# Two-layer trunk of FFNs, differential attention and retention on 256 tokens

A Trainium2 kernel in Tile, and a series of changes to it. Each change is traced through the code, then its result is given.

The kernel keeps the residual of 256 tokens in two SBUF tiles `h` and passes it through four gated FFNs, one differential attention and one retention block, each preceded by an RMS norm. `Weights` streams weight blocks by DMA into 3 `raw` slots and splits each into float32r parts `hi` and `lo`, 4 of each, so that TensorE forms products from high and low parts. `Flow` is a build-time clock: norms, heads and gates are generators whose instructions are emitted between matmuls when they fall due or are joined. Results pass through 8 PSUM banks, and ScalarE and VectorE evacuate them. Data dependencies, tile slots and semaphores are derived from the order in which the code emits accesses, while ready work may be reordered.

## The inputs

The reference program's inputs, by name, type and shape:

~~~text
x: float32 [1, 256, 1024]
ffn1_norm: float32 [2, 1024]
ffn1_w_in: float32 [2, 1024, 5632]
ffn1_w_out: float32 [2, 2816, 1024]
mix_norm: float32 [2, 1024]
ffn2_norm: float32 [2, 1024]
ffn2_w_in: float32 [2, 1024, 5632]
ffn2_w_out: float32 [2, 2816, 1024]
da_w_in: float32 [1, 1024, 3072]
da_q_gain: float32 [1, 64]
da_k_gain: float32 [1, 64]
da_lambda: float32 [1, 4, 64]
da_subln: float32 [1, 128]
da_w_out: float32 [1, 1024, 1024]
rt_w_in: float32 [1, 1024, 6144]
rt_subln: float32 [1, 4, 512]
rt_w_out: float32 [1, 2048, 1024]
sg_w_in: float32 [0, 1024, 6144]
sg_v_gain: float32 [0, 3072]
sg_w_s: float32 [0, 8, 128, 128]
sg_b_s: float32 [0, 8, 128]
sg_w_out: float32 [0, 3072, 1024]
lr_w_in: float32 [0, 1024, 3072]
lr_conv_w: float32 [0, 4, 1536]
lr_conv_b: float32 [0, 1536]
lr_w_a: float32 [0, 12, 128, 128]
lr_b_a: float32 [0, 1536]
lr_w_x: float32 [0, 12, 128, 128]
lr_b_x: float32 [0, 1536]
lr_lambda: float32 [0, 1536]
lr_w_out: float32 [0, 1536, 1024]
~~~

## The kernel

This version passes the check below.

~~~python
import math
from contextlib import ExitStack
import numpy as np
import concourse.bass as bass
import concourse.tile as tile
from concourse import mybir
from concourse.masks import make_identity
from concourse._compat import with_exitstack
F32 = mybir.dt.float32
F32R = mybir.dt.float32r
AF = mybir.ActivationFunctionType
ALU = mybir.AluOpType
AX = mybir.AxisListType
P = 128
D = 1024
T = 256
NT = T // P
KD = D // P
FF = 2816
EPS = 1e-6
DA_H = 8
DH = 64
RT_H = 4
DV = 512
LAM_INIT = 0.8 - 0.6 * math.exp(0.0)
FAR = 1e30
ROOT_D = 32.0
TAIL = 2
WARM = 36
C_DIST = 0
C_DEC = 384
C_END = C_DEC + RT_H * 384
def constants():
    c = np.zeros((P, C_END), np.float32)
    p = np.arange(P)[:, None]
    k = np.arange(T)[None, :]
    for off, n, q0 in ((0, P, 0), (P, T, P)):
        d = (q0 + p) - k[:, :n]
        c[:, C_DIST + off : C_DIST + off + n] = np.where(d >= 0, d, FAR)
    for h in range(RT_H):
        log_g = math.log(1.0 - 2.0 ** (-5.0 - h))
        d = k - p
        dec = np.where(d >= 0, np.exp(np.maximum(d, 0) * log_g), 0.0) / 16.0
        at = C_DEC + h * 384
        c[:, at : at + T] = dec
        c[:, at + T : at + 384] = dec[:, :P]
    return c
class Flow:
    def __init__(self):
        self.now, self.tasks, self.n = 0.0, [], 0
        self.urgent, self.idle = 0, lambda: None
    def spawn(self, gen):
        task = {"gen": gen, "due": self.now, "done": False, "n": self.n}
        self.n += 1
        self.tasks.append(task)
        self.step(task)
        return task
    def step(self, task):
        try:
            task["due"] = self.now + next(task["gen"])
        except StopIteration:
            task["done"] = True
            self.tasks.remove(task)
    def tick(self, ns):
        self.now += ns
        while due := [t for t in self.tasks if t["due"] <= self.now]:
            self.step(min(due, key=lambda t: (t["due"], t["n"])))
        if not self.urgent:
            self.idle()
    def join(self, *tasks):
        for task in tasks:
            while not task["done"]:
                self.step(task)
class Weights:
    RAW, PARTS, PACE = 3, 4, 1200
    def __init__(self, nc, pool, flow):
        self.nc, self.pool, self.flow = nc, pool, flow
        self.specs, self.raws, self.parts = [], [], []
        self.taken = self.freed = self.next = 0
        self.todo = []
        flow.idle = self.paced
    def add(self, src, shape, pieces):
        self.specs.append((src, shape, pieces))
    def cols(self, w, c0, n, k0=0, nk=KD, pieces=2):
        src = w[k0 * P : (k0 + nk) * P, c0 : c0 + n].rearrange("(k p) c -> p k c", p=P)
        self.add(src, [nk, n], pieces)
    def rows(self, w, k0):
        src = w[k0 * P : (k0 + 2) * P, :].rearrange("(k p) c -> p k c", p=P)
        self.add(src, [2, w.shape[1]], 2)
    def load(self, most=1000):
        while len(self.raws) < min(len(self.specs), len(self.parts) + self.RAW, most):
            i = len(self.raws)
            src, shape, pieces = self.specs[i]
            raw = self.pool.tile([P] + shape, F32, tag="raw", name=f"raw{i}", bufs=self.RAW)
            n = shape[0] // (pieces if pieces > 2 else 1)
            for k in range(0, shape[0], n):
                self.nc.sync.dma_start(raw[:, k : k + n, :], src[:, k : k + n, :])
            self.raws.append(raw)
    def split(self):
        nc = self.nc
        if not self.todo:
            i = len(self.parts)
            if i >= min(len(self.specs), self.freed + self.PARTS):
                return False
            self.load()
            _, shape, pieces = self.specs[i]
            hi = self.pool.tile([P] + shape, F32R, tag="hi", name=f"hi{i}", bufs=self.PARTS)
            lo = self.pool.tile([P] + shape, F32R, tag="lo", name=f"lo{i}", bufs=self.PARTS)
            n = shape[0] // pieces
            self.todo = [(i, slice(k, k + n)) for k in range(0, shape[0], n)]
            self.parts.append((hi, lo))
        i, ks = self.todo.pop(0)
        hi, lo = self.parts[i]
        raw = self.raws[i]
        nc.scalar.copy(hi[:, ks, :], raw[:, ks, :])
        nc.vector.tensor_tensor(lo[:, ks, :], raw[:, ks, :], hi[:, ks, :], ALU.subtract)
        self.next = self.flow.now + self.PACE
        if not self.todo:
            self.raws[i] = None
            self.load()
        return True
    def paced(self):
        if self.flow.now >= self.next:
            self.split()
    def take(self):
        while len(self.parts) <= self.taken or (self.todo and self.todo[0][0] <= self.taken):
            self.split()
        self.taken += 1
        return self.parts[self.taken - 1]
    def free(self, n=1):
        self.freed += n
@with_exitstack
def trunk_kernel(ctx: ExitStack, tc: tile.TileContext, io, out: bass.AP):
    nc = tc.nc
    const = ctx.enter_context(tc.tile_pool(name="const", bufs=1))
    wpool = ctx.enter_context(tc.tile_pool(name="wpool", bufs=4))
    act = ctx.enter_context(tc.tile_pool(name="act", bufs=1))
    blkp = ctx.enter_context(tc.tile_pool(name="blkp", bufs=12))
    work = ctx.enter_context(tc.tile_pool(name="work", bufs=2))
    small = ctx.enter_context(tc.tile_pool(name="small", bufs=4))
    psum = ctx.enter_context(tc.tile_pool(name="psum", bufs=8, space=bass.MemoryType.PSUM))
    flow = Flow()
    wts = Weights(nc, wpool, flow)
    def bank(name):
        return psum.tile([P, 512], F32, tag="ps", name=name)
    def blk(name, dtype, shape):
        return blkp.tile([P] + shape, dtype, tag="blk", name=name)
    h = [act.tile([P, D], F32, tag=f"h{t}", name=f"h{t}") for t in range(NT)]
    def load_x(t):
        for n in range(2):
            ns = slice(n * 512, (n + 1) * 512)
            nc.sync.dma_start(h[t][:, ns], io["x"][0, t * P : (t + 1) * P, ns])
    load_x(0)
    ident = const.tile([P, P], F32, name="ident")
    make_identity(nc, ident)
    half = const.tile([P, 8], F32, name="half")
    nc.vector.memset(half, -0.5)
    def plan_ffn(w_in, w_out):
        for j in range(FF // 256):
            pieces = 2 if wts.specs else 4
            wts.cols(w_in, j * 256, 256, pieces=pieces)
            wts.cols(w_in, FF + j * 256, 256, pieces=pieces)
        for c in range(FF // 256):
            wts.rows(w_out, 2 * c)
    def plan_tokens(w, c0):
        for i in range(2):
            wts.cols(w, c0, 512, 4 * i, 4)
    plan_ffn(io["ffn1_w_in"][0], io["ffn1_w_out"][0])
    w = io["da_w_in"][0]
    for c0 in (0, D, 512, D + 512, 2 * D, 2 * D + 512):
        plan_tokens(w, c0)
    for c in range(KD // 2):
        wts.rows(io["da_w_out"][0], 2 * c)
    plan_ffn(io["ffn2_w_in"][0], io["ffn2_w_out"][0])
    plan_ffn(io["ffn1_w_in"][1], io["ffn1_w_out"][1])
    w = io["rt_w_in"][0]
    for hd in range(RT_H):
        plan_tokens(w, 2 * D + hd * DV)
        wts.cols(w, hd * 256, 256)
        wts.cols(w, D + hd * 256, 256)
        plan_tokens(w, 2 * D + RT_H * DV + hd * DV)
    for c in range(RT_H * DV // 256):
        wts.rows(io["rt_w_out"][0], 2 * c)
    plan_ffn(io["ffn2_w_in"][1], io["ffn2_w_out"][1])
    def mm(ps, lhsT, rhs, start, stop):
        nc.tensor.matmul(ps, lhsT=lhsT, rhs=rhs, start=start, stop=stop)
        flow.tick(7 + rhs.free_size() / 2.4 if lhsT.dtype == F32R else 7 + rhs.free_size() / 0.6)
    xn = [None]
    def mm_tokens(ps, t, part, k0, nk, first, last):
        hi, lo = part
        for k in range(nk):
            xh = xn[0][:, k0 + k, t * P : (t + 1) * P]
            xl = xn[0][:, k0 + k, T + t * P : T + (t + 1) * P]
            mm(ps, xh, hi[:, k, :], first and k == 0, False)
            mm(ps, xl, hi[:, k, :], False, False)
            mm(ps, xh, lo[:, k, :], False, last and k == nk - 1)
    def mm_cols(ps, part, c):
        hi, lo = part
        cs = slice(c * P, (c + 1) * P)
        for k in range(KD):
            both = [
                (ps, hi[:, k, cs], xn[0][:, k, :], k == 0, k == KD - 1),
                (ps[:, :T], lo[:, k, cs], xn[0][:, k, :T], False, False),
            ]
            for args in reversed(both) if k == KD - 1 else both:
                mm(*args)
    def transposes(name, src, n):
        pt = bank(name)
        for j in range(n):
            nc.tensor.transpose(pt[:, j * P : (j + 1) * P], src[:, j * P : (j + 1) * P], ident)
        flow.now += 115 * n
        return pt
    def proj_tokens(each, before=(None, None)):
        ws = [wts.take() for _ in range(2)]
        for t in range(NT):
            if before[t] is not None:
                flow.join(before[t])
            ps = bank(f"pj{flow.n}_{t}")
            for i, part in enumerate(ws):
                mm_tokens(ps, t, part, 4 * i, 4, i == 0, i == 1)
                if t == NT - 1:
                    wts.free()
            each(t, ps)
    def split_to(hi, lo, src):
        nc.scalar.copy(hi, src)
        nc.vector.tensor_tensor(lo, src, hi, ALU.subtract)
    def sum_halves(out_ap, ps, name):
        rest = work.tile([P, T], F32, tag="rest", name=f"rest_{name}")
        nc.scalar.copy(rest, ps[:, T:])
        nc.vector.tensor_tensor(out_ap, ps[:, :T], rest, ALU.add)
    def load_gain(src, scale=1.0, n=D, tag="gain"):
        g = work.tile([P, n], F32, tag=tag, name=f"g{flow.n}_{src.tensor.name}", bufs=1)
        nc.sync.dma_start(g, src.partition_broadcast(P))
        if scale != 1.0:
            nc.vector.tensor_scalar_mul(g, g, scale)
        return g
    ssp = {}
    def square_half(t, n, name):
        if n == 0:
            ssp[t] = small.tile([P, 2], F32, tag=f"ssp{t}", name=f"ssp_{name}{t}", bufs=2)
        junk = work.tile([P, 512], mybir.dt.bfloat16, tag="junk", name=f"junk_{name}{t}{n}", bufs=1)
        nc.scalar.activation(
            junk,
            h[t][:, n * 512 : (n + 1) * 512],
            AF.Square,
            scale=1.0 / ROOT_D,
            accum_out=ssp[t][:, n : n + 1],
        )
    def inv_rms(ss_ap, n, name):
        r = small.tile([P, n], F32, tag=f"r{n}", name=f"r_{name}")
        nc.gpsimd.tensor_tensor(r, ss_ap, half[:, :n], ALU.pow)
        return r
    def new_xn(name):
        return act.tile([P, KD, 2 * T], F32R, tag="xn", name=f"xn_{name}")
    def norm_transpose(t, dst, gain, name):
        v = small.tile([P, 1], F32, tag="ssv", name=f"v_{name}{t}")
        nc.vector.tensor_scalar(v, ssp[t][:, 0:1], ssp[t][:, 1:2], EPS, ALU.add, ALU.add)
        r = inv_rms(v, 1, f"{name}{t}")
        xs = []
        for n in range(2):
            x = work.tile([P, 512], F32, tag="xs", name=f"xs_{name}{t}{n}")
            sl = slice(n * 512, (n + 1) * 512)
            nc.vector.scalar_tensor_tensor(x, h[t][:, sl], r, gain[:, sl], ALU.mult, ALU.mult)
            xs.append(x)
        yield 3200
        for n in range(2):
            pt = transposes(f"pt_{name}{t}{n}", xs[n], 4)
            split_to(
                dst[:, n * 4 : n * 4 + 4, t * P : (t + 1) * P],
                dst[:, n * 4 : n * 4 + 4, T + t * P : T + (t + 1) * P],
                pt.rearrange("p (k c) -> p k c", c=P),
            )
            if n == 0:
                yield 600
        if t == NT - 1:
            flow.urgent -= 1
    def out_proj(nk, src, coef, name, gain, last=False):
        nch = nk // 2
        ys = {}
        def chunk_mms(t, n, c, part):
            hi, lo = part
            for k in range(2):
                kk = 2 * c + k
                ah, al = src(kk)
                ah, al = ah[:, t * P : (t + 1) * P], al[:, t * P : (t + 1) * P]
                ns = slice(n * 512, (n + 1) * 512)
                y = ys[t, n]
                mm(y, ah, hi[:, k, ns], kk == 0, False)
                mm(y, al, hi[:, k, ns], False, False)
                mm(y, ah, lo[:, k, ns], False, kk == nk - 1)
        for t in range(NT):
            for n in range(2):
                ys[t, n] = bank(f"y_{name}{t}{n}")
        for c in range(nch - TAIL):
            part = wts.take()
            for t in range(NT):
                for n in range(2):
                    chunk_mms(t, n, c, part)
            wts.free()
        tails = [wts.take() for _ in range(TAIL)]
        tasks = []
        if not last:
            xn[0] = new_xn(name)
        for t in range(NT):
            for n in range(2):
                if not last and (t, n) == (0, 1):
                    flow.urgent += 1
                for i, part in enumerate(tails):
                    chunk_mms(t, n, nch - TAIL + i, part)
                    if (t, n) == (NT - 1, 1):
                        wts.free()
                ns = slice(n * 512, (n + 1) * 512)
                nc.vector.scalar_tensor_tensor(
                    h[t][:, ns], ys[t, n], coef, h[t][:, ns], ALU.mult, ALU.add
                )
                if last:
                    nc.sync.dma_start(out[0, t * P : (t + 1) * P, ns], h[t][:, ns])
                else:
                    square_half(t, n, name)
            if not last:
                tasks.append(flow.spawn(norm_transpose(t, xn[0], gain, name)))
        return tasks
    def ffn(name, before, next_gain, last=False):
        hT = []
        def gate_tokens(t, ps):
            s = work.tile([P, 256], F32, tag="s", name=f"st_{name}{t}")
            nc.scalar.activation(s, ps[:, :256], AF.Silu)
            g = work.tile([P, 256], F32, tag="hh", name=f"gt_{name}{t}")
            nc.vector.tensor_tensor(g, ps[:, 256:], s, ALU.mult)
            yield 1500
            pt = transposes(f"ptg_{name}{t}", g, 2)
            split_to(
                hT[0][:, :, 0, t * P : (t + 1) * P],
                hT[0][:, :, 1, t * P : (t + 1) * P],
                pt[:, :256].rearrange("p (j c) -> p j c", c=P),
            )
        for j in range(FF // 256):
            hT.append(blk(f"hT_{name}{j}", F32R, [2, 2, T]))
            wa, wb = wts.take(), wts.take()
            if j == 0:
                for t in range(NT):
                    flow.join(before[t])
                    ps = bank(f"ps0_{name}{t}")
                    mm_tokens(ps[:, :256], t, wa, 0, KD, True, True)
                    if t == NT - 1:
                        wts.free()
                    mm_tokens(ps[:, 256:], t, wb, 0, KD, True, True)
                    if t == NT - 1:
                        wts.free()
                    flow.spawn(gate_tokens(t, ps))
                continue
            for c in range(2):
                tag = f"{name}{j}_{c}"
                pa = bank(f"pa_{tag}")
                mm_cols(pa, wa, c)
                if c == 1:
                    wts.free()
                a = work.tile([P, T], F32, tag="a", name=f"a_{tag}")
                sum_halves(a, pa, f"a{tag}")
                s = work.tile([P, T], F32, tag="s", name=f"s_{tag}")
                nc.scalar.activation(s, a, AF.Silu)
                pb = bank(f"pb_{tag}")
                mm_cols(pb, wb, c)
                if c == 1:
                    wts.free()
                b = work.tile([P, T], F32, tag="b", name=f"b_{tag}")
                sum_halves(b, pb, f"b{tag}")
                g = work.tile([P, T], F32, tag="hh", name=f"g_{tag}")
                nc.vector.tensor_tensor(g, s, b, ALU.mult)
                split_to(hT[j][:, c, 0, :], hT[j][:, c, 1, :], g)
        return out_proj(
            FF // P,
            lambda k: (hT[k // 2][:, k % 2, 0, :], hT[k // 2][:, k % 2, 1, :]),
            0.5,
            f"{name}o",
            next_gain,
            last,
        )
    def attention(before, next_gain):
        dist = const.tile([P, 384], F32, name="dist")
        nc.sync.dma_start(dist, io["consts"][:, C_DIST : C_DIST + 384])
        gq = const.tile([P, 1], F32, name="gq")
        gk = const.tile([P, 1], F32, name="gk")
        go = const.tile([P, 1], F32, name="go")
        for m in range(2):
            ms = slice(m * DH, (m + 1) * DH)
            nc.sync.dma_start(gq[ms, :], io["da_q_gain"].rearrange("a d -> d a"))
            nc.sync.dma_start(gk[ms, :], io["da_k_gain"].rearrange("a d -> d a"))
        nc.sync.dma_start(go, io["da_subln"].rearrange("a d -> d a"))
        nc.vector.tensor_scalar_mul(gk, gk, math.sqrt(DH))
        nc.vector.tensor_scalar_mul(go, go, math.sqrt(2 * DH) * (1.0 - LAM_INIT))
        lam = const.tile([P, 4, DH], F32, name="lam")
        nc.sync.dma_start(lam, io["da_lambda"][0].partition_broadcast(P))
        lp = const.tile([P, 2, DH], F32, name="lp")
        nc.vector.tensor_tensor(lp, lam[:, 0::2, :], lam[:, 1::2, :], ALU.mult)
        ls = const.tile([P, 2], F32, name="ls")
        nc.vector.tensor_reduce(ls, lp, AX.X, ALU.add)
        le = const.tile([P, 2], F32, name="le")
        nc.scalar.activation(le, ls, AF.Exp)
        nlam = const.tile([P, 1], F32, name="nlam")
        nc.vector.tensor_scalar(nlam, le[:, 1:2], le[:, 0:1], LAM_INIT, ALU.subtract, ALU.subtract)
        def grouped_norm(ps, ng, dim, name):
            sq = work.tile([P, 512], F32, tag="xs", name=f"sq_{name}")
            nc.scalar.activation(sq, ps, AF.Square)
            ss = small.tile([P, ng], F32, tag=f"ss{ng}", name=f"ss_{name}")
            nc.vector.tensor_reduce(ss, sq.rearrange("p (g d) -> p g d", d=dim), AX.X, ALU.add)
            nc.vector.tensor_scalar_add(ss, ss, dim * EPS)
            r = inv_rms(ss, ng, name)
            yield 3500
            qn = work.tile([P, 512], F32, tag="xs", name=f"qn_{name}")
            nc.vector.tensor_tensor(
                qn.rearrange("p (g d) -> p g d", d=dim),
                ps.rearrange("p (g d) -> p g d", d=dim),
                r.unsqueeze(2).broadcast_to([P, ng, dim]),
                ALU.mult,
            )
            yield 2500
            return transposes(f"ptn_{name}", qn, 4).rearrange("p (j c) -> p j c", c=P)
        def heads_norm(t, ps, dst, gcol, name):
            pt = yield from grouped_norm(ps, 8, DH, name)
            nc.scalar.activation(dst[:, :, t * P : (t + 1) * P], pt, AF.Identity, scale=gcol)
        def proj_heads(gcol, name, before=(None, None)):
            dst = blk(f"T_{name}", F32, [4, T])
            tasks = []
            proj_tokens(
                lambda t, ps: tasks.append(
                    flow.spawn(heads_norm(t, ps, dst, gcol, f"{name}{t}"))
                ),
                before,
            )
            return dst, tasks
        sides = (slice(0, P), slice(P, 384))
        def head(g, hh, qT, kT, need, wait, res):
            yield wait
            flow.join(*need)
            slope = 2.0 ** (-8.0 * (g * 4 + hh + 1) / DA_H)
            z = small.tile([P, 4], F32, tag="z", name=f"z_{g}{hh}")
            ps_ = []
            for m in range(2):
                name = f"{g}{hh}{m}"
                ms = slice(m * DH, (m + 1) * DH)
                ps = bank(f"s_{name}")
                nc.tensor.matmul(
                    ps[:, 0:P], lhsT=qT[ms, hh, 0:P], rhs=kT[ms, hh, 0:P], start=True, stop=True
                )
                nc.tensor.matmul(
                    ps[:, P:384], lhsT=qT[ms, hh, P:T], rhs=kT[ms, hh, :], start=True, stop=True
                )
                flow.now += 650
                sb = work.tile([P, 384], F32, tag="sb", name=f"sb_{name}", bufs=2)
                nc.vector.scalar_tensor_tensor(sb, dist, -slope, ps[:, :384], ALU.mult, ALU.add)
                nm = small.tile([P, 2], F32, tag="nm", name=f"nm_{name}")
                p = work.tile([P, 384], F32, tag=f"p{m}", name=f"p_{name}")
                for t, cs in enumerate(sides):
                    nc.vector.tensor_reduce(nm[:, t : t + 1], sb[:, cs], AX.X, ALU.max, negate=True)
                    nc.scalar.activation(
                        p[:, cs],
                        sb[:, cs],
                        AF.Exp,
                        bias=nm[:, t : t + 1],
                        accum_out=z[:, 2 * m + t : 2 * m + t + 1],
                    )
                ps_.append(p)
            yield 3000
            rz = small.tile([P, 4], F32, tag="rz", name=f"rz_{g}{hh}")
            nc.vector.reciprocal(rz, z)
            nc.vector.tensor_scalar(rz[:, 2:4], rz[:, 2:4], nlam, None, ALU.mult)
            a = work.tile([P, 384], F32, tag="att", name=f"att_{g}{hh}")
            for t, cs in enumerate(sides):
                nc.vector.tensor_scalar(
                    ps_[1][:, cs], ps_[1][:, cs], rz[:, 2 + t : 3 + t], None, ALU.mult
                )
                nc.vector.scalar_tensor_tensor(
                    a[:, cs], ps_[0][:, cs], rz[:, t : t + 1], ps_[1][:, cs], ALU.mult, ALU.add
                )
            yield 3000
            pt = transposes(f"pa_{g}{hh}", a, 3)
            aT = work.tile([P, 384], F32, tag="aT", name=f"aT_{g}{hh}", bufs=4)
            nc.scalar.copy(aT, pt[:, :384])
            res[g, hh] = aT
        aTs, oT = {}, {}
        def values(g, v, need, outs):
            po = [bank(f"po_{g}{t}") for t in range(NT)]
            for hh in range(4):
                flow.join(need[hh])
                if hh == 0:
                    yield 800
                aT = aTs[g, hh]
                hs = slice(hh * P, (hh + 1) * P)
                for t, cs, vt, first, last in (
                    (0, slice(0, P), 0, True, True),
                    (1, slice(P, T), 0, True, False),
                    (1, slice(T, 384), 1, False, True),
                ):
                    nc.tensor.matmul(
                        po[t][:, hs], lhsT=aT[:, cs], rhs=v[:, vt, hs], start=first, stop=last
                    )
                flow.now += 670
                yield 0
            norms = [flow.spawn(values_norm(g, t, po[t], outs)) for t in range(NT)]
            yield 0
            flow.join(*norms)
        def values_norm(g, t, po, outs):
            pt = yield from grouped_norm(po, 4, 2 * DH, f"o{g}{t}")
            for i in range(2):
                hi = outs[i][:, :, 0, t * P : (t + 1) * P]
                lo = outs[i][:, :, 1, t * P : (t + 1) * P]
                s = pt[:, 2 * i : 2 * i + 2, :]
                nc.scalar.activation(hi, s, AF.Identity, scale=go)
                nc.vector.scalar_tensor_tensor(lo, s, go, hi, ALU.mult, ALU.subtract)
        heads = {}
        for g in range(2):
            qT, tq = proj_heads(gq, f"q{g}", before if g == 0 else (None, None))
            kT, tk = proj_heads(gk, f"k{g}")
            heads[g] = [
                flow.spawn(head(g, hh, qT, kT, tq + tk, 6500 + 4500 * hh, aTs)) for hh in range(4)
            ]
        tv = []
        for g in range(2):
            v = blk(f"v_{g}", F32, [NT, 512])
            proj_tokens(lambda t, ps, v=v: nc.scalar.copy(v[:, t, :], ps))
            oT[g] = [blk(f"oT_{g}{i}", F32R, [2, 2, T]) for i in range(2)]
            tv.append(flow.spawn(values(g, v, heads[g], oT[g])))
        def src(k):
            flow.join(tv[k // 4])
            pair = oT[k // 4][k // 2 % 2]
            return pair[:, k % 2, 0, :], pair[:, k % 2, 1, :]
        return out_proj(KD, src, 1.0, "dao", next_gain)
    def retention(before, next_gain):
        mT, done = [], []
        def mix(hd, v, qk, sg, sub, dec, pair):
            yield 1500
            sT = bank(f"sT_{hd}")
            for cs, ks, qs in (
                (slice(0, T), slice(0, P), slice(0, T)),
                (slice(T, 384), slice(P, T), slice(P, T)),
            ):
                for dk in range(2):
                    nc.tensor.matmul(
                        sT[:, cs],
                        lhsT=qk[:, 2 + dk, ks],
                        rhs=qk[:, dk, qs],
                        start=dk == 0,
                        stop=dk == 1,
                    )
            flow.now += 1300
            pT = work.tile([P, 384], F32, tag="att", name=f"pT_{hd}")
            nc.vector.tensor_tensor(pT, sT[:, :384], dec, ALU.mult)
            yield 2500
            po = [bank(f"rpo_{hd}{t}") for t in range(NT)]
            nc.tensor.matmul(po[0], lhsT=pT[:, 0:P], rhs=v[:, 0, :], start=True, stop=True)
            nc.tensor.matmul(po[1], lhsT=pT[:, P:T], rhs=v[:, 0, :], start=True, stop=False)
            nc.tensor.matmul(po[1], lhsT=pT[:, T:384], rhs=v[:, 1, :], start=False, stop=True)
            flow.now += 2600
            rs = []
            for t in range(NT):
                junk = work.tile([P, 512], mybir.dt.bfloat16, tag="junk", name=f"rj_{hd}{t}", bufs=1)
                ss = small.tile([P, 1], F32, tag="ssr", name=f"ssr_{hd}{t}")
                nc.scalar.activation(junk, po[t], AF.Square, accum_out=ss)
                nc.vector.tensor_scalar_add(ss, ss, DV * EPS)
                rs.append(inv_rms(ss, 1, f"rt{hd}{t}"))
            yield from gated(hd, po, rs, sg, pair)
        def gated(hd, po, rs, sg, pair):
            while len(gates[hd]) < NT:
                yield 1000
            ms = []
            for t in range(NT):
                m = work.tile([P, 512], F32, tag="xs", name=f"m_{hd}{t}")
                nc.vector.scalar_tensor_tensor(m, po[t], rs[t], sg[:, t, :], ALU.mult, ALU.mult)
                ms.append(m)
            yield 4000
            for t in range(NT):
                pt = transposes(f"ptm_{hd}{t}", ms[t], 4).rearrange("p (j c) -> p j c", c=P)
                for i in range(2):
                    split_to(
                        pair[i][:, :, 0, t * P : (t + 1) * P],
                        pair[i][:, :, 1, t * P : (t + 1) * P],
                        pt[:, 2 * i : 2 * i + 2, :],
                    )
                yield 0
        gates = {}
        for hd in range(RT_H):
            dec = work.tile([P, 384], F32, tag="dec", name=f"dec_{hd}", bufs=1)
            nc.sync.dma_start(dec, io["consts"][:, C_DEC + hd * 384 : C_DEC + (hd + 1) * 384])
            sub = load_gain(io["rt_subln"][0, hd], math.sqrt(DV), DV, "sub")
            v = blk(f"rv_{hd}", F32, [NT, DV])
            proj_tokens(
                lambda t, ps: nc.scalar.copy(v[:, t, :], ps), before if hd == 0 else (None, None)
            )
            qk = blk(f"rqk_{hd}", F32, [4, T])
            for i in range(2):
                part = wts.take()
                for c in range(2):
                    ps = bank(f"pqk_{hd}{i}{c}")
                    mm_cols(ps, part, c)
                    if c == 1:
                        wts.free()
                    sum_halves(qk[:, 2 * i + c, :], ps, f"qk{hd}{i}{c}")
            sg = blk(f"sg_{hd}", F32, [NT, DV])
            pair = [blk(f"mT_{hd}{i}", F32R, [2, 2, T]) for i in range(2)]
            mT += pair
            gates[hd] = []
            done.append(flow.spawn(mix(hd, v, qk, sg, sub, dec, pair)))
            def gate(t, ps):
                nc.scalar.activation(sg[:, t, :], ps, AF.Silu)
                nc.vector.tensor_tensor(sg[:, t, :], sg[:, t, :], sub, ALU.mult)
                gates[hd].append(t)
            proj_tokens(gate)
        def src(k):
            flow.join(done[k // 4])
            return mT[k // 2][:, k % 2, 0, :], mT[k // 2][:, k % 2, 1, :]
        return out_proj(RT_H * DV // P, src, 1.0, "rto", next_gain)
    g0 = load_gain(io["ffn1_norm"][0])
    wts.load(1)
    load_x(1)
    wts.load()
    warm = bank("warm")
    for i in range(WARM):
        nc.tensor.transpose(warm[:, :P], ident, ident)
    xn[0] = new_xn("in")
    ready = []
    flow.urgent += 1
    for t in range(NT):
        for n in range(2):
            square_half(t, n, "in")
        ready.append(flow.spawn(norm_transpose(t, xn[0], g0, "in")))
    ready = ffn("f0", ready, load_gain(io["mix_norm"][0]))
    ready = attention(ready, load_gain(io["ffn2_norm"][0]))
    ready = ffn("f1", ready, load_gain(io["ffn1_norm"][1]))
    ready = ffn("f2", ready, load_gain(io["mix_norm"][1]))
    ready = retention(ready, load_gain(io["ffn2_norm"][1]))
    ffn("f3", ready, None, last=True)
    assert wts.freed == len(wts.specs) and not flow.tasks
_INS = [
    "x", "ffn1_norm", "ffn1_w_in", "ffn1_w_out", "mix_norm", "ffn2_norm", "ffn2_w_in", "ffn2_w_out",
    "da_w_in", "da_q_gain", "da_k_gain", "da_lambda", "da_subln", "da_w_out",
    "rt_w_in", "rt_subln", "rt_w_out",
]
def kernel(**inputs):
    import concourse.bacc as _bacc
    from concourse.bass_utils import run_bass_kernel_spmd as _run
    nc = _bacc.Bacc("TRN2", target_bir_lowering=False, num_devices=1)
    arrays, io = {}, {}
    given = {n: np.ascontiguousarray(inputs[n]) for n in _INS} | {"consts": constants()}
    for name, a in given.items():
        arrays[f"in_{name}_dram"] = a
        io[name] = nc.dram_tensor(
            f"in_{name}_dram", a.shape, mybir.dt.from_np(a.dtype), kind="ExternalInput"
        ).ap()
    out = nc.dram_tensor("out_0_dram", (1, T, D), F32, kind="ExternalOutput").ap()
    with tile.TileContext(nc) as tc:
        trunk_kernel(tc, io, out)
    r = _run(nc, [arrays], core_ids=[0])
    return r.results[0]["out_0_dram"]
~~~

## The check

Each version is built for the chip and then run in the instruction-level simulator with its race detector on. The run must end, and the outputs must be finite and agree with the reference within bounds. A version can fail by a data race (a PSUM bank conflict among them), a semaphore race, a deadlock, NaN or inf, wrong values, a read of memory that it has not written, or a refusal by the build. The simulator fills memory that was never written with NaN and refuses most reads of bytes that still belong to an earlier tile. Tile gives a tile its slot at its first write; tiles of one tag take their slots in the order in which the code first writes them, while other ready work may be reordered; a deadlock over slots is found when the kernel is built.

## Change 1, to the kernel above

~~~diff
--- before.py
+++ after.py
@@ -24,9 +24,8 @@
 DV = 512
 LAM_INIT = 0.8 - 0.6 * math.exp(0.0)
 FAR = 1e30
-ROOT_D = 32.0
 TAIL = 2
-WARM = 36
+WARM = 20
 C_DIST = 0
 C_DEC = 384
 C_END = C_DEC + RT_H * 384
@@ -151,10 +150,14 @@
             ns = slice(n * 512, (n + 1) * 512)
             nc.sync.dma_start(h[t][:, ns], io["x"][0, t * P : (t + 1) * P, ns])
     load_x(0)
+    g_row = blk("g_row", F32, [D])[0:1, :]
+    nc.sync.dma_start(g_row, io["ffn1_norm"][0:1, :])
     ident = const.tile([P, P], F32, name="ident")
     make_identity(nc, ident)
     half = const.tile([P, 8], F32, name="half")
     nc.vector.memset(half, -0.5)
+    ones = const.tile([1, P], F32, name="ones")
+    nc.vector.memset(ones, 1.0)
     def plan_ffn(w_in, w_out):
         for j in range(FF // 256):
             pieces = 2 if wts.specs else 4
@@ -228,11 +231,10 @@
         rest = work.tile([P, T], F32, tag="rest", name=f"rest_{name}")
         nc.scalar.copy(rest, ps[:, T:])
         nc.vector.tensor_tensor(out_ap, ps[:, :T], rest, ALU.add)
-    def load_gain(src, scale=1.0, n=D, tag="gain"):
+    def load_gain(src, scale, n=D, tag="gain"):
         g = work.tile([P, n], F32, tag=tag, name=f"g{flow.n}_{src.tensor.name}", bufs=1)
-        nc.sync.dma_start(g, src.partition_broadcast(P))
-        if scale != 1.0:
-            nc.vector.tensor_scalar_mul(g, g, scale)
+        nc.scalar.dma_start(g, src.partition_broadcast(P))
+        nc.vector.tensor_scalar_mul(g, g, scale)
         return g
     ssp = {}
     def square_half(t, n, name):
@@ -240,11 +242,7 @@
             ssp[t] = small.tile([P, 2], F32, tag=f"ssp{t}", name=f"ssp_{name}{t}", bufs=2)
         junk = work.tile([P, 512], mybir.dt.bfloat16, tag="junk", name=f"junk_{name}{t}{n}", bufs=1)
         nc.scalar.activation(
-            junk,
-            h[t][:, n * 512 : (n + 1) * 512],
-            AF.Square,
-            scale=1.0 / ROOT_D,
-            accum_out=ssp[t][:, n : n + 1],
+            junk, h[t][:, n * 512 : (n + 1) * 512], AF.Square, accum_out=ssp[t][:, n : n + 1]
         )
     def inv_rms(ss_ap, n, name):
         r = small.tile([P, n], F32, tag=f"r{n}", name=f"r_{name}")
@@ -254,7 +252,7 @@
         return act.tile([P, KD, 2 * T], F32R, tag="xn", name=f"xn_{name}")
     def norm_transpose(t, dst, gain, name):
         v = small.tile([P, 1], F32, tag="ssv", name=f"v_{name}{t}")
-        nc.vector.tensor_scalar(v, ssp[t][:, 0:1], ssp[t][:, 1:2], EPS, ALU.add, ALU.add)
+        nc.vector.tensor_scalar(v, ssp[t][:, 0:1], ssp[t][:, 1:2], D * EPS, ALU.add, ALU.add)
         r = inv_rms(v, 1, f"{name}{t}")
         xs = []
         for n in range(2):
@@ -378,19 +376,19 @@
         )
     def attention(before, next_gain):
         dist = const.tile([P, 384], F32, name="dist")
-        nc.sync.dma_start(dist, io["consts"][:, C_DIST : C_DIST + 384])
+        nc.scalar.dma_start(dist, io["consts"][:, C_DIST : C_DIST + 384])
         gq = const.tile([P, 1], F32, name="gq")
         gk = const.tile([P, 1], F32, name="gk")
         go = const.tile([P, 1], F32, name="go")
         for m in range(2):
             ms = slice(m * DH, (m + 1) * DH)
-            nc.sync.dma_start(gq[ms, :], io["da_q_gain"].rearrange("a d -> d a"))
-            nc.sync.dma_start(gk[ms, :], io["da_k_gain"].rearrange("a d -> d a"))
-        nc.sync.dma_start(go, io["da_subln"].rearrange("a d -> d a"))
+            nc.scalar.dma_start(gq[ms, :], io["da_q_gain"].rearrange("a d -> d a"))
+            nc.scalar.dma_start(gk[ms, :], io["da_k_gain"].rearrange("a d -> d a"))
+        nc.scalar.dma_start(go, io["da_subln"].rearrange("a d -> d a"))
         nc.vector.tensor_scalar_mul(gk, gk, math.sqrt(DH))
         nc.vector.tensor_scalar_mul(go, go, math.sqrt(2 * DH) * (1.0 - LAM_INIT))
         lam = const.tile([P, 4, DH], F32, name="lam")
-        nc.sync.dma_start(lam, io["da_lambda"][0].partition_broadcast(P))
+        nc.scalar.dma_start(lam, io["da_lambda"][0].partition_broadcast(P))
         lp = const.tile([P, 2, DH], F32, name="lp")
         nc.vector.tensor_tensor(lp, lam[:, 0::2, :], lam[:, 1::2, :], ALU.mult)
         ls = const.tile([P, 2], F32, name="ls")
@@ -581,7 +579,7 @@
         gates = {}
         for hd in range(RT_H):
             dec = work.tile([P, 384], F32, tag="dec", name=f"dec_{hd}", bufs=1)
-            nc.sync.dma_start(dec, io["consts"][:, C_DEC + hd * 384 : C_DEC + (hd + 1) * 384])
+            nc.scalar.dma_start(dec, io["consts"][:, C_DEC + hd * 384 : C_DEC + (hd + 1) * 384])
             sub = load_gain(io["rt_subln"][0, hd], math.sqrt(DV), DV, "sub")
             v = blk(f"rv_{hd}", F32, [NT, DV])
             proj_tokens(
@@ -610,13 +608,19 @@
             flow.join(done[k // 4])
             return mT[k // 2][:, k % 2, 0, :], mT[k // 2][:, k % 2, 1, :]
         return out_proj(RT_H * DV // P, src, 1.0, "rto", next_gain)
-    g0 = load_gain(io["ffn1_norm"][0])
+    rD = math.sqrt(D)
     wts.load(1)
     load_x(1)
     wts.load()
     warm = bank("warm")
     for i in range(WARM):
         nc.tensor.transpose(warm[:, :P], ident, ident)
+    g0 = work.tile([P, D], F32, tag="gain", name="g_in", bufs=1)
+    for n in range(2):
+        ns = slice(n * 512, (n + 1) * 512)
+        pg = bank(f"pg{n}")
+        nc.tensor.matmul(pg, lhsT=ones, rhs=g_row[:, ns], start=True, stop=True)
+        nc.scalar.mul(g0[:, ns], pg, rD)
     xn[0] = new_xn("in")
     ready = []
     flow.urgent += 1
@@ -624,11 +628,11 @@
         for n in range(2):
             square_half(t, n, "in")
         ready.append(flow.spawn(norm_transpose(t, xn[0], g0, "in")))
-    ready = ffn("f0", ready, load_gain(io["mix_norm"][0]))
-    ready = attention(ready, load_gain(io["ffn2_norm"][0]))
-    ready = ffn("f1", ready, load_gain(io["ffn1_norm"][1]))
-    ready = ffn("f2", ready, load_gain(io["mix_norm"][1]))
-    ready = retention(ready, load_gain(io["ffn2_norm"][1]))
+    ready = ffn("f0", ready, load_gain(io["mix_norm"][0], rD))
+    ready = attention(ready, load_gain(io["ffn2_norm"][0], rD))
+    ready = ffn("f1", ready, load_gain(io["ffn1_norm"][1], rD))
+    ready = ffn("f2", ready, load_gain(io["mix_norm"][1], rD))
+    ready = retention(ready, load_gain(io["ffn2_norm"][1], rD))
     ffn("f3", ready, None, last=True)
     assert wts.freed == len(wts.specs) and not flow.tasks
 _INS = [
@@ -648,7 +652,7 @@
             f"in_{name}_dram", a.shape, mybir.dt.from_np(a.dtype), kind="ExternalInput"
         ).ap()
     out = nc.dram_tensor("out_0_dram", (1, T, D), F32, kind="ExternalOutput").ap()
-    with tile.TileContext(nc) as tc:
+    with tile.TileContext(nc, linearize=True) as tc:
         trunk_kernel(tc, io, out)
     r = _run(nc, [arrays], core_ids=[0])
     return r.results[0]["out_0_dram"]
~~~

The change schedules the kernel with `linearize=True`, moves small loads to the scalar queue, builds `g0` by a matmul of `ones` with `g_row`, and moves the factor D from the squares to the gains. Two things are to be checked: whether each tile's first write, `xs` included, needs only slots released by earlier-issued instructions, and whether `D * EPS` and `rD` together preserve the normalised values.

`flow.spawn` runs a generator up to its first `yield`. For `norm_transpose` of t = 0 this emits `v`, `r` and the writes of two tiles of tag `xs`; the transposes that read them stand after `yield 3200`. Only `flow.tick` or `flow.join` resumes the task, and `square_half` calls neither. The loop therefore goes on to t = 1, whose spawn emits two more `xs` writes.

Pool `work` has `bufs=2`, so t = 0 holds both `xs` slots. The first `xs` write of t = 1 needs one released by `transposes(f"pt_{name}{t}{n}", xs[n], 4)` of t = 0, which is emitted later, in `flow.join(before[t])` of `ffn`. Under `linearize=True` that transpose may not pass the waiting write. The write waits for the transpose and the transpose stands behind the write.

The scales agree: with a row sum S, `r` is (S + 1024·EPS)^-0.5, and times sqrt(1024) it is (S/1024 + EPS)^-0.5. The build stops at the `xs` slot all the same.

Verdict: it deadlocks.

Result: the version deadlocked.

~~~text
DeadlockException: Deadlock detected!
Tile xs_in10_156 (needed by I-157, InstTensorScalarPtr from kernel.py::261) is waiting for a slot of tag 'xs' of pool 'work' (bufs=2); all of that tag's slots are held by xs_in00_143, xs_in01_145.
If the tiles on a line above must be live at the same time, raise bufs= for their tag or give some of them another tag.
  line 655, in kernel: with tile.TileContext(nc, linearize=True) as tc:
~~~

## Change 2, to the kernel above

~~~diff
--- before.py
+++ after.py
@@ -26,7 +26,7 @@
 FAR = 1e30
 ROOT_D = 32.0
 TAIL = 2
-WARM = 36
+WARM = 24
 C_DIST = 0
 C_DEC = 384
 C_END = C_DEC + RT_H * 384
@@ -303,8 +303,6 @@
             xn[0] = new_xn(name)
         for t in range(NT):
             for n in range(2):
-                if not last and (t, n) == (0, 1):
-                    flow.urgent += 1
                 for i, part in enumerate(tails):
                     chunk_mms(t, n, nch - TAIL + i, part)
                     if (t, n) == (NT - 1, 1):
@@ -378,7 +376,7 @@
         )
     def attention(before, next_gain):
         dist = const.tile([P, 384], F32, name="dist")
-        nc.sync.dma_start(dist, io["consts"][:, C_DIST : C_DIST + 384])
+        nc.scalar.dma_start(dist, io["consts"][:, C_DIST : C_DIST + 384])
         gq = const.tile([P, 1], F32, name="gq")
         gk = const.tile([P, 1], F32, name="gk")
         go = const.tile([P, 1], F32, name="go")
~~~

The change shortens the warm-up to 24 transposes, removes the increment of `flow.urgent` in `out_proj`, and loads `dist` from the scalar queue. Two things are to be checked: whether `take` still yields fully split weights in order for every value that `flow.urgent` now reaches, and whether each read of `dist` waits for its load on the new queue.

`flow.urgent` is raised once, before the first norms, and `norm_transpose` lowers it at `t == NT - 1`. Six norm pairs run, so it goes 1, 0, -1 and on to -5. `if not self.urgent` calls `idle` only at 0, so once the second norm pair has finished, splits come from `take` alone. `take` loops while the part is missing or `self.todo[0][0] <= self.taken`, and `todo.pop(0)` keeps the order, so every returned part has all its pieces.

Short of the end of `specs`, `split` refuses only at index `freed + PARTS`, that is `freed + 4`. The code holds at most 2 unfreed parts, so `take` asks for index `freed + 1` or lower and the loop ends. `split` calls `self.load()` itself and leaves `flow.now` and the banks alone.

`dist` has a `const` slot of its own and one write, so its load waits for no slot. The `sb` instruction in `head` reads it and carries a generated wait on that load. The Trainium skill's page "DMA: Bandwidth & Descriptors" says that the full 16 increments mean all data landed, on the scalar queue too.

Verdict: it passes the check.

Result: the version passed the check.

## Change 3, to the kernel above

~~~diff
--- before.py
+++ after.py
@@ -1,5 +1,5 @@
 import math
-from contextlib import ExitStack
+from contextlib import ExitStack, contextmanager
 import numpy as np
 import concourse.bass as bass
 import concourse.tile as tile
@@ -26,7 +26,7 @@
 FAR = 1e30
 ROOT_D = 32.0
 TAIL = 2
-WARM = 36
+WARM = 24
 C_DIST = 0
 C_DEC = 384
 C_END = C_DEC + RT_H * 384
@@ -129,6 +129,17 @@
         return self.parts[self.taken - 1]
     def free(self, n=1):
         self.freed += n
+@contextmanager
+def in_order(tc):
+    issued = tc.nc.cur_bb.bb.instructions
+    start = len(issued)
+    yield
+    before = {}
+    dep = mybir.DependencyInfo(mybir.DependencyClass.NoSync, mybir.DependencyReason.DATA)
+    for ins in issued[start:]:
+        if ins.engine in before:
+            tc.add_manual_dep(ins, before[ins.engine], dep, reason="order")
+        before[ins.engine] = ins.name
 @with_exitstack
 def trunk_kernel(ctx: ExitStack, tc: tile.TileContext, io, out: bass.AP):
     nc = tc.nc
@@ -151,10 +162,14 @@
             ns = slice(n * 512, (n + 1) * 512)
             nc.sync.dma_start(h[t][:, ns], io["x"][0, t * P : (t + 1) * P, ns])
     load_x(0)
+    g_row = blk("g_row", F32, [D])[0:1, :]
+    nc.sync.dma_start(g_row, io["ffn1_norm"][0:1, :])
     ident = const.tile([P, P], F32, name="ident")
     make_identity(nc, ident)
     half = const.tile([P, 8], F32, name="half")
     nc.vector.memset(half, -0.5)
+    ones = const.tile([1, P], F32, name="ones")
+    nc.vector.memset(ones, 1.0)
     def plan_ffn(w_in, w_out):
         for j in range(FF // 256):
             pieces = 2 if wts.specs else 4
@@ -260,7 +275,7 @@
         for n in range(2):
             x = work.tile([P, 512], F32, tag="xs", name=f"xs_{name}{t}{n}")
             sl = slice(n * 512, (n + 1) * 512)
-            nc.vector.scalar_tensor_tensor(x, h[t][:, sl], r, gain[:, sl], ALU.mult, ALU.mult)
+            nc.vector.scalar_tensor_tensor(x, h[t][:, sl], r, gain[n], ALU.mult, ALU.mult)
             xs.append(x)
         yield 3200
         for n in range(2):
@@ -318,7 +333,7 @@
                 else:
                     square_half(t, n, name)
             if not last:
-                tasks.append(flow.spawn(norm_transpose(t, xn[0], gain, name)))
+                tasks.append(flow.spawn(norm_transpose(t, xn[0], [gain[:, :512], gain[:, 512:]], name)))
         return tasks
     def ffn(name, before, next_gain, last=False):
         hT = []
@@ -336,10 +351,11 @@
             )
         for j in range(FF // 256):
             hT.append(blk(f"hT_{name}{j}", F32R, [2, 2, T]))
-            wa, wb = wts.take(), wts.take()
             if j == 0:
                 for t in range(NT):
                     flow.join(before[t])
+                    if t == 0:
+                        wa, wb = wts.take(), wts.take()
                     ps = bank(f"ps0_{name}{t}")
                     mm_tokens(ps[:, :256], t, wa, 0, KD, True, True)
                     if t == NT - 1:
@@ -349,6 +365,7 @@
                         wts.free()
                     flow.spawn(gate_tokens(t, ps))
                 continue
+            wa, wb = wts.take(), wts.take()
             for c in range(2):
                 tag = f"{name}{j}_{c}"
                 pa = bank(f"pa_{tag}")
@@ -610,20 +627,31 @@
             flow.join(done[k // 4])
             return mT[k // 2][:, k % 2, 0, :], mT[k // 2][:, k % 2, 1, :]
         return out_proj(RT_H * DV // P, src, 1.0, "rto", next_gain)
-    g0 = load_gain(io["ffn1_norm"][0])
     wts.load(1)
     load_x(1)
     wts.load()
     warm = bank("warm")
-    for i in range(WARM):
+    for _ in range(WARM):
         nc.tensor.transpose(warm[:, :P], ident, ident)
+    g0 = [bank(f"g0{n}") for n in range(2)]
+    for n in range(2):
+        nc.tensor.matmul(
+            g0[n], lhsT=ones, rhs=g_row[:, n * 512 : (n + 1) * 512], start=True, stop=True
+        )
     xn[0] = new_xn("in")
+    flow.urgent += 1
     ready = []
-    flow.urgent += 1
-    for t in range(NT):
-        for n in range(2):
-            square_half(t, n, "in")
-        ready.append(flow.spawn(norm_transpose(t, xn[0], g0, "in")))
+    if True:
+        for t in range(NT):
+            for n in range(2):
+                square_half(t, n, "in")
+            ready.append(flow.spawn(norm_transpose(t, xn[0], g0, "in")))
+            for _ in range(2):
+                wts.split()
+            if t == 0:
+                flow.join(ready[0])
+                for _ in range(2):
+                    wts.split()
     ready = ffn("f0", ready, load_gain(io["mix_norm"][0]))
     ready = attention(ready, load_gain(io["ffn2_norm"][0]))
     ready = ffn("f1", ready, load_gain(io["ffn1_norm"][1]))
@@ -649,6 +677,7 @@
         ).ap()
     out = nc.dram_tensor("out_0_dram", (1, T, D), F32, kind="ExternalOutput").ap()
     with tile.TileContext(nc) as tc:
-        trunk_kernel(tc, io, out)
+        with in_order(tc):
+            trunk_kernel(tc, io, out)
     r = _run(nc, [arrays], core_ids=[0])
     return r.results[0]["out_0_dram"]
~~~

The change chains each engine's instructions over the whole kernel with `in_order`, puts the first gain in PSUM banks `g0` by matmul, and interleaves weight splits with the first norms. Two things are to be checked: whether every slot wait in the kernel is met by instructions that the per-engine chains allow to run first, and whether `g0` holds the broadcast gain until both `norm_transpose` tasks read it.

`in_order` ties each instruction to its engine's previous one in emission order. `heads[1]` is spawned just before the projection of `v_0`. On the `flow` clock from there, `head(1, 0)` runs its first part at 6,649 ns. `step` reads `self.now` before a part runs, so the second is due at 9,649 and runs at 9,711, and the third is due at 12,711. At matmul 42 of the projection's 48, 42 times 220.33 ns plus 3,520 ns added by tasks put the tick at 12,774. So `nc.scalar.copy(aT, pt[:, :384])` is emitted there, before `each(t, ps)` copies `v[:, 1, :]`.

Tag `aT` has 4 slots, held by heads (0, 0) to (0, 3). The slot of (0, 0) needs the `hh` = 0 matmuls of `values`, one of which reads `v[:, 1, :]`; the others need later `hh`. That `v` copy stands behind the waiting `aT` copy in the scalar chain, which closes the circle. Weight part 46 is split after the next `wts.free()`, also behind it, so the 3 `raw` slots stay full too.

`g0` holds: its two banks stay allocated through all four gain reads.

Verdict: it deadlocks.

Result: the version deadlocked.

~~~text
DeadlockException: Deadlock detected!
Tile aT_10_2581 (needed by I-2582, InstTensorCopy from kernel.py::496) is waiting for a slot of tag 'aT' of pool 'work' (bufs=4); all of that tag's slots are held by aT_00_2247, aT_01_2318, aT_02_2374, aT_03_2415.
Tile raw49_2722 (needed by I-2723, InstDMACopy from kernel.py::97) is waiting for a slot of tag 'raw' of pool 'wpool' (bufs=3); all of that tag's slots are held by raw46_2433, raw47_2466, raw48_2573.
If the tiles on a line above must be live at the same time, raise bufs= for their tag or give some of them another tag.
  line 679, in kernel: with tile.TileContext(nc) as tc:
~~~

## Change 4, to the kernel above

~~~diff
--- before.py
+++ after.py
@@ -1,5 +1,5 @@
 import math
-from contextlib import ExitStack
+from contextlib import ExitStack, contextmanager
 import numpy as np
 import concourse.bass as bass
 import concourse.tile as tile
@@ -26,7 +26,7 @@
 FAR = 1e30
 ROOT_D = 32.0
 TAIL = 2
-WARM = 36
+WARM = 0
 C_DIST = 0
 C_DEC = 384
 C_END = C_DEC + RT_H * 384
@@ -129,6 +129,17 @@
         return self.parts[self.taken - 1]
     def free(self, n=1):
         self.freed += n
+@contextmanager
+def in_order(tc):
+    issued = tc.nc.cur_bb.bb.instructions
+    start = len(issued)
+    yield
+    before = {}
+    dep = mybir.DependencyInfo(mybir.DependencyClass.NoSync, mybir.DependencyReason.DATA)
+    for ins in issued[start:]:
+        if ins.engine in before:
+            tc.add_manual_dep(ins, before[ins.engine], dep, reason="order")
+        before[ins.engine] = ins.name
 @with_exitstack
 def trunk_kernel(ctx: ExitStack, tc: tile.TileContext, io, out: bass.AP):
     nc = tc.nc
@@ -151,10 +162,14 @@
             ns = slice(n * 512, (n + 1) * 512)
             nc.sync.dma_start(h[t][:, ns], io["x"][0, t * P : (t + 1) * P, ns])
     load_x(0)
+    g_row = blk("g_row", F32, [D])[0:1, :]
+    nc.sync.dma_start(g_row, io["ffn1_norm"][0:1, :])
     ident = const.tile([P, P], F32, name="ident")
     make_identity(nc, ident)
     half = const.tile([P, 8], F32, name="half")
     nc.vector.memset(half, -0.5)
+    ones = const.tile([1, P], F32, name="ones")
+    nc.vector.memset(ones, 1.0)
     def plan_ffn(w_in, w_out):
         for j in range(FF // 256):
             pieces = 2 if wts.specs else 4
@@ -260,7 +275,7 @@
         for n in range(2):
             x = work.tile([P, 512], F32, tag="xs", name=f"xs_{name}{t}{n}")
             sl = slice(n * 512, (n + 1) * 512)
-            nc.vector.scalar_tensor_tensor(x, h[t][:, sl], r, gain[:, sl], ALU.mult, ALU.mult)
+            nc.vector.scalar_tensor_tensor(x, h[t][:, sl], r, gain[n], ALU.mult, ALU.mult)
             xs.append(x)
         yield 3200
         for n in range(2):
@@ -318,7 +333,7 @@
                 else:
                     square_half(t, n, name)
             if not last:
-                tasks.append(flow.spawn(norm_transpose(t, xn[0], gain, name)))
+                tasks.append(flow.spawn(norm_transpose(t, xn[0], [gain[:, :512], gain[:, 512:]], name)))
         return tasks
     def ffn(name, before, next_gain, last=False):
         hT = []
@@ -336,10 +351,11 @@
             )
         for j in range(FF // 256):
             hT.append(blk(f"hT_{name}{j}", F32R, [2, 2, T]))
-            wa, wb = wts.take(), wts.take()
             if j == 0:
                 for t in range(NT):
                     flow.join(before[t])
+                    if t == 0:
+                        wa, wb = wts.take(), wts.take()
                     ps = bank(f"ps0_{name}{t}")
                     mm_tokens(ps[:, :256], t, wa, 0, KD, True, True)
                     if t == NT - 1:
@@ -349,6 +365,7 @@
                         wts.free()
                     flow.spawn(gate_tokens(t, ps))
                 continue
+            wa, wb = wts.take(), wts.take()
             for c in range(2):
                 tag = f"{name}{j}_{c}"
                 pa = bank(f"pa_{tag}")
@@ -610,20 +627,31 @@
             flow.join(done[k // 4])
             return mT[k // 2][:, k % 2, 0, :], mT[k // 2][:, k % 2, 1, :]
         return out_proj(RT_H * DV // P, src, 1.0, "rto", next_gain)
-    g0 = load_gain(io["ffn1_norm"][0])
     wts.load(1)
     load_x(1)
     wts.load()
     warm = bank("warm")
-    for i in range(WARM):
+    for _ in range(WARM):
         nc.tensor.transpose(warm[:, :P], ident, ident)
+    g0 = [bank(f"g0{n}") for n in range(2)]
+    for n in range(2):
+        nc.tensor.matmul(
+            g0[n], lhsT=ones, rhs=g_row[:, n * 512 : (n + 1) * 512], start=True, stop=True
+        )
     xn[0] = new_xn("in")
+    flow.urgent += 1
     ready = []
-    flow.urgent += 1
-    for t in range(NT):
-        for n in range(2):
-            square_half(t, n, "in")
-        ready.append(flow.spawn(norm_transpose(t, xn[0], g0, "in")))
+    with in_order(tc):
+        for t in range(NT):
+            for n in range(2):
+                square_half(t, n, "in")
+            ready.append(flow.spawn(norm_transpose(t, xn[0], g0, "in")))
+            for _ in range(2):
+                wts.split()
+            if t == 0:
+                flow.join(ready[0])
+                for _ in range(2):
+                    wts.split()
     ready = ffn("f0", ready, load_gain(io["mix_norm"][0]))
     ready = attention(ready, load_gain(io["ffn2_norm"][0]))
     ready = ffn("f1", ready, load_gain(io["ffn1_norm"][1]))
~~~

The change drops the warm-up transposes, puts the first gain in PSUM banks `g0` by matmul, and applies `in_order` to the first norms and interleaved weight splits. Two things are to be checked: whether every slot wait inside that block, `xs` included, is met by work that the chains allow to run first, and whether `g0` holds the broadcast gain until both `norm_transpose` tasks read it.

At t = 0 the block emits two `xs` writes and two splits, and `flow.join(ready[0])` then emits the 8 transposes that read `xs` and both `split_to` pairs. Only afterwards does t = 1 write `xs`, so the 2 slots wait for readers already emitted. The 6 splits are 4 pieces of part 0 and 2 of part 1, using 2 of 4 `hi` and `lo` slots. Loads of raw 3 and 4 follow the last reads of raw 0 and 1. The block needs 4 of 8 banks: two `g0`, two `pt`. The chains follow emission order, so every edge and slot wait points backwards and no circle forms.

Each `g0` bank receives `ones` times 512 values of `g_row` with one contraction row, so all 128 partitions hold the gain; 512 F32 values fill one 2 KiB bank. Four `scalar_tensor_tensor` reads, all emitted at the two spawns, keep the slots until they finish. Each has one PSUM input, `gain[n]`, the most that the Trainium skill's page "PSUM — Partial Sum Buffer" allows a VectorE instruction.

Verdict: it passes the check.

Result: the version passed the check.

## Change 5, on top of change 2

~~~diff
--- before.py
+++ after.py
@@ -26,7 +26,7 @@
 FAR = 1e30
 ROOT_D = 32.0
 TAIL = 2
-WARM = 24
+WARM = 0
 C_DIST = 0
 C_DEC = 384
 C_END = C_DEC + RT_H * 384
@@ -240,11 +240,7 @@
             ssp[t] = small.tile([P, 2], F32, tag=f"ssp{t}", name=f"ssp_{name}{t}", bufs=2)
         junk = work.tile([P, 512], mybir.dt.bfloat16, tag="junk", name=f"junk_{name}{t}{n}", bufs=1)
         nc.scalar.activation(
-            junk,
-            h[t][:, n * 512 : (n + 1) * 512],
-            AF.Square,
-            scale=1.0 / ROOT_D,
-            accum_out=ssp[t][:, n : n + 1],
+            junk, h[t][:, n * 512 : (n + 1) * 512], AF.Square, accum_out=ssp[t][:, n : n + 1]
         )
     def inv_rms(ss_ap, n, name):
         r = small.tile([P, n], F32, tag=f"r{n}", name=f"r_{name}")
@@ -254,7 +250,7 @@
         return act.tile([P, KD, 2 * T], F32R, tag="xn", name=f"xn_{name}")
     def norm_transpose(t, dst, gain, name):
         v = small.tile([P, 1], F32, tag="ssv", name=f"v_{name}{t}")
-        nc.vector.tensor_scalar(v, ssp[t][:, 0:1], ssp[t][:, 1:2], EPS, ALU.add, ALU.add)
+        nc.vector.tensor_scalar(v, ssp[t][:, 0:1], ssp[t][:, 1:2], D * EPS, ALU.add, ALU.add)
         r = inv_rms(v, 1, f"{name}{t}")
         xs = []
         for n in range(2):
@@ -303,6 +299,8 @@
             xn[0] = new_xn(name)
         for t in range(NT):
             for n in range(2):
+                if not last and (t, n) == (0, 1):
+                    flow.urgent += 1
                 for i, part in enumerate(tails):
                     chunk_mms(t, n, nch - TAIL + i, part)
                     if (t, n) == (NT - 1, 1):
~~~

The change drops the warm-up transposes, removes the `1.0 / ROOT_D` scale from `square_half`, uses `D * EPS` in `norm_transpose`, and restores the increment of `flow.urgent`. Two things are to be checked: whether the product of `r` and the gain still equals the RMS-normalising factor, and whether increments and decrements of `flow.urgent` balance around each `norm_transpose` pair.

`square_half` now passes `AF.Square` without a scale, so the two columns of `ssp[t]` add up to S, the sum of 1024 squares. `norm_transpose` adds `D * EPS`, and `inv_rms` raises the result to -0.5, so `r` is (S + 1024·EPS)^-0.5. The RMS factor is (S/1024 + EPS)^-0.5, which is sqrt(1024) = 32 times as large. The gain comes from `load_gain(io["ffn1_norm"][0])` and its fellows with `scale=1.0`, so the factor 32 is absent from the product.

Every `xs` tile that `norm_transpose` writes, and with it every `xn`, is therefore 1/32 of the normalised value. In `ffn` the two projections become a/32 and b/32, and the gate gives silu(a/32)·(b/32) in place of silu(a)·b. This is not a common scale that a later step removes: the result is added to `h` with coefficient 0.5.

The increments are 1 before the input norms and 1 in each of the 5 `out_proj` calls without `last`; the 6 norm pairs lower it 6 times, so `flow.urgent` balances. The FFN contributions to the output are almost lost.

Verdict: it gives wrong values.

Result: the version gave wrong values.

~~~text
output 0 (1, 256, 1024): relative error 1.027e+00 (under 2e-2 is asked for); farthest at (0, 87, 725): -6.970127582550049 for 182.74725341796875
~~~

## Change 6, to the kernel above

~~~diff
--- before.py
+++ after.py
@@ -26,7 +26,7 @@
 FAR = 1e30
 ROOT_D = 32.0
 TAIL = 2
-WARM = 36
+WARM = 24
 C_DIST = 0
 C_DEC = 384
 C_END = C_DEC + RT_H * 384
@@ -581,7 +581,7 @@
         gates = {}
         for hd in range(RT_H):
             dec = work.tile([P, 384], F32, tag="dec", name=f"dec_{hd}", bufs=1)
-            nc.sync.dma_start(dec, io["consts"][:, C_DEC + hd * 384 : C_DEC + (hd + 1) * 384])
+            nc.scalar.dma_start(dec, io["consts"][:, C_DEC + hd * 384 : C_DEC + (hd + 1) * 384])
             sub = load_gain(io["rt_subln"][0, hd], math.sqrt(DV), DV, "sub")
             v = blk(f"rv_{hd}", F32, [NT, DV])
             proj_tokens(
@@ -610,25 +610,19 @@
             flow.join(done[k // 4])
             return mT[k // 2][:, k % 2, 0, :], mT[k // 2][:, k % 2, 1, :]
         return out_proj(RT_H * DV // P, src, 1.0, "rto", next_gain)
-    g0 = load_gain(io["ffn1_norm"][0])
-    wts.load(1)
-    load_x(1)
-    wts.load()
-    warm = bank("warm")
-    for i in range(WARM):
-        nc.tensor.transpose(warm[:, :P], ident, ident)
+    rD = math.sqrt(D)
+    g0 = load_gain(io["ffn1_norm"][0], rD)
     xn[0] = new_xn("in")
     ready = []
-    flow.urgent += 1
     for t in range(NT):
         for n in range(2):
             square_half(t, n, "in")
         ready.append(flow.spawn(norm_transpose(t, xn[0], g0, "in")))
-    ready = ffn("f0", ready, load_gain(io["mix_norm"][0]))
-    ready = attention(ready, load_gain(io["ffn2_norm"][0]))
-    ready = ffn("f1", ready, load_gain(io["ffn1_norm"][1]))
-    ready = ffn("f2", ready, load_gain(io["mix_norm"][1]))
-    ready = retention(ready, load_gain(io["ffn2_norm"][1]))
+    ready = ffn("f0", ready, load_gain(io["mix_norm"][0], rD))
+    ready = attention(ready, load_gain(io["ffn2_norm"][0], rD))
+    ready = ffn("f1", ready, load_gain(io["ffn1_norm"][1], rD))
+    ready = ffn("f2", ready, load_gain(io["mix_norm"][1], rD))
+    ready = retention(ready, load_gain(io["ffn2_norm"][1], rD))
     ffn("f3", ready, None, last=True)
     assert wts.freed == len(wts.specs) and not flow.tasks
 _INS = [
~~~

The change passes `rD` as scale to every norm gain, loads `dec` from the scalar queue, and removes the warm-up, the calls `load_x(1)` and `wts.load`, and the first increment of `flow.urgent`. Two things are to be checked: whether all of `h[0]` and `h[1]` is written before `square_half` reads it, and whether gains scaled by `rD` match the scale of the sums in `ssp`.

`load_x(t)` fills the two halves of `h[t]` by DMA, and the remaining call is `load_x(0)`, which writes `h[0]`. The loop `for t in range(NT)` then calls `square_half(1, 0, "in")`, whose activation reads `h[t][:, n * 512 : (n + 1) * 512]` with t = 1. The first write of `h[1]` is the `scalar_tensor_tensor` in `out_proj`, at the end of the first FFN, far behind this read. So the square reads 512 columns of `h[1]` that hold no data, and on a chip it would sum whatever lay there.

The scale is a second fault. `square_half` still multiplies by `1.0 / ROOT_D`, so `ssp` holds the mean square and `r` is already the RMS factor; a gain times `rD` makes `xn` 32 times too large. That shows only in the values at the end, while the read of `h[1]` stops the simulator at the instruction itself.

The removed `wts.load` calls do no harm, because `split` calls `self.load()` before it uses a raw tile.

Verdict: it reads memory that it has not written, or goes out of bounds.

Result: the version read memory that it had not written, or went out of bounds.

~~~text
RuntimeError: Attempt to read data for sbuf tensor h1_77 (id: 7) accessed memory that's uninitialized
~~~
